# A change to a kernel

A Trainium2 kernel in raw Bass. Each change is traced through the code before it is run; then its result is given, and at the end why.

## The inputs

From the reference program:

~~~python
D_MODEL = 1024
BATCH = 1
SEQ = 1024
DEPTH = 2
DEC_BATCH = 8
DEC_SEQ = 1
PAST_LEN = 2048
PAGE_SIZE = 128
N_A = DEPTH // 2
N_B = DEPTH - N_A
GLA_HEADS = 4
GLA_DK = D_MODEL // 2 // GLA_HEADS
GLA_DV = (3 * D_MODEL // 4) // GLA_HEADS
GLA_QK = GLA_HEADS * GLA_DK
GLA_V = GLA_HEADS * GLA_DV
GLA_RANK = 16
GLA_TAU = 16.0
GLA_CHUNK = 64
HEAD_DIM = 64
DIL_KV_HEADS = 4
DIL_PAIRS = ((128, 1), (512, 4), (2048, 16))
N_GROUPS = len(DIL_PAIRS)
WIN_MAX = max(w for w, _ in DIL_PAIRS)
B_Q = N_GROUPS * DIL_KV_HEADS * HEAD_DIM
B_KV = DIL_KV_HEADS * HEAD_DIM
MEM_TOKENS = 256
MEM_HEADS = 4
MEM_Q = MEM_HEADS * HEAD_DIM
A_SPLITS = [GLA_QK, 2 * GLA_QK, 2 * GLA_QK + GLA_V, 2 * GLA_QK + 2 * GLA_V,
            2 * GLA_QK + 2 * GLA_V + GLA_RANK]
A_IN = 2 * GLA_QK + 2 * GLA_V + GLA_RANK + MEM_Q
A_OUT = GLA_V + MEM_Q
B_IN = B_Q + MEM_Q
B_OUT = B_KV + MEM_Q
D_FF = -(-8 * D_MODEL // (3 * 256)) * 256
ROPE_THETA = 10000.0
EPS = 1e-6
def setup_inputs(seed: int = 0) -> dict:
    key = jax.random.key(seed)
    ks = iter(jax.random.split(key, 32))
    def nrm(shape, scale):
        return jax.random.normal(next(ks), shape, jnp.float32) * scale
    def gain(shape):
        return 1.0 + nrm(shape, 0.05)
    win_rows = min(WIN_MAX, PAST_LEN)
    return {
        "x_prompt": nrm((BATCH, SEQ, D_MODEL), 1.0),
        "x_sample": nrm((DEC_BATCH, DEC_SEQ, D_MODEL), 1.0),
        "state_gla": nrm((N_A, DEC_BATCH, GLA_HEADS, GLA_DK, GLA_DV), 0.5),
        "cache_win_k": nrm((DEC_BATCH, win_rows, DIL_KV_HEADS, HEAD_DIM), 1.0),
        "cache_win_v": nrm((DEC_BATCH, win_rows, DIL_KV_HEADS, HEAD_DIM), 1.0),
        "cache_mem_k": nrm((DEPTH, DEC_BATCH, MEM_TOKENS, MEM_HEADS, HEAD_DIM), 1.0),
        "cache_mem_v": nrm((DEPTH, DEC_BATCH, MEM_TOKENS, MEM_HEADS, HEAD_DIM), 1.0),
        "mem_prompt": nrm((BATCH, MEM_TOKENS, D_MODEL), 1.0),
        "norm1": gain((DEPTH, D_MODEL)),
        "norm2": gain((DEPTH, D_MODEL)),
        "a_w_in": nrm((N_A, D_MODEL, A_IN), D_MODEL ** -0.5),
        "a_w_gate2": nrm((N_A, GLA_RANK, GLA_QK), GLA_RANK ** -0.5),
        "a_b_gate": nrm((N_A, GLA_QK), 0.1),
        "a_g_onorm": gain((N_A, GLA_DV)),
        "a_w_out": nrm((N_A, A_OUT, D_MODEL), A_OUT ** -0.5),
        "kv_norm": gain((D_MODEL,)),
        "w_kv": nrm((D_MODEL, 2 * B_KV), D_MODEL ** -0.5),
        "g_k": gain((HEAD_DIM,)),
        "b_w_in": nrm((N_B, D_MODEL, B_IN), D_MODEL ** -0.5),
        "b_g_q": gain((N_B, HEAD_DIM)),
        "b_w_out": nrm((N_B, B_OUT, D_MODEL), B_OUT ** -0.5),
        "mem_norm": gain((DEPTH, D_MODEL)),
        "w_mem_kv": nrm((DEPTH, D_MODEL, 2 * MEM_Q), D_MODEL ** -0.5),
        "g_mem_q": gain((DEPTH, HEAD_DIM)),
        "g_mem_k": gain((DEPTH, HEAD_DIM)),
        "w_ffn_gu": nrm((DEPTH, D_MODEL, 2 * D_FF), D_MODEL ** -0.5),
        "w_ffn_down": nrm((DEPTH, D_FF, D_MODEL), D_FF ** -0.5),
    }
def setup_inputs(seed=0):
    import zlib
    import numpy as np
    out = dict(_drawn_inputs(seed))
    spreads = {}
    factors = {'b_g_q': 8.0, 'g_mem_q': 8.0}
    for name, (base, spread) in spreads.items():
        noise = np.random.default_rng([zlib.crc32(name.encode()), seed]).standard_normal(out[name].shape)
        drawn = base * np.exp(spread * noise) if base else spread * noise
        out[name] = __import__('jax').numpy.asarray(drawn.astype(out[name].dtype))
    for name, factor in factors.items():
        out[name] = (out[name] * factor).astype(out[name].dtype)
    return out
~~~

## The kernel

This version passes the check below. Parts that the changes do not touch are left out, as marked.

~~~python
from contextlib import ExitStack
import numpy as np
import concourse.bass as bass
from concourse import mybir
F32 = mybir.dt.float32
F32R = mybir.dt.float32r
BF16 = mybir.dt.bfloat16
U8 = mybir.dt.uint8
ACT = mybir.ActivationFunctionType
ALU = mybir.AluOpType
AX = mybir.AxisListType
P = 128
D = 1024
KT = D // P
SEQ, NB = 1024, 8
T = SEQ + NB
CH = T // 3
NCH = 3
MEM = 256
HD = 64
# ... lines 21 to 30 left out
A_M, A_R, A_Q, A_K, A_V, A_G = range(0, 2), (2,), range(3, 7), range(7, 11), range(11, 17), range(17, 23)
NA_IN = 23
B_M, B_K, B_Q, B_V = range(0, 2), range(2, 4), range(4, 10), range(10, 12)
NB_IN = 12
NB_NORM = 30
U_MEM = 0
U_AIN = U_MEM + 8
U_AOUT = U_AIN + NA_IN
U_KV = U_AOUT + KT
U_BOUT = U_KV + NB_IN
NUNIT = U_BOUT + 4
# ... lines 42 to 71 left out
def last_added(order, c):
    return order.index((KT - 1 if c < NCH - 1 else KT - 2, c))
# ... lines 74 to 102 left out
    return out
def key_blocks(g, blk):
    before = {0: blk - 1 if blk >= 1 else None, 1: blk - 4 if blk >= 4 else None, 2: None}[g]
    return ([(before, True)] if before is not None else []) + [(blk, False)]
W_STEPS = [(0, range(0, 4), 0, False), (0, range(1, 4), 1, True), (2, range(0, 4), 0, False), (2, range(4, 8), 0, False),
           (1, range(0, 4), 0, False), (0, range(4, 8), 0, False), (0, range(4, 8), 1, True), (1, range(4, 8), 0, False), (1, range(4, 8), 4, True)]
W_OPENS = {0: (0,), 2: (1,)}
W_HALF = (5, 9)
MAX_ORDER = [(0, 0), (1, 0), (0, 1), (0, 2), (1, 1), (1, 2)]
NW = len(W_STEPS)
def trunk_program(nc, x_d, mem_d, w_d, gu_d, dn_d, cst_d, lvl_d, tri_d, gain_d, gate2_d, rope_d, state_d,
                  cmk_d, cmv_d, wink_d, winv_d,
                  y_d, gstate_d, sstate_d, kwin_d, vwin_d, mk_d, mv_d):
    ctx = ExitStack()
    with ctx:
        def at(name, shape, offset, dt=F32):
            return nc.alloc_sbuf_tensor_at(name, shape, dt, offset=offset)
        def bank(i):
            return ctx.enter_context(nc.psum_tensor(f"bank{i}", [P, 512], F32))
        def sem(name):
            return ctx.enter_context(nc.semaphore(name))
        ROW = T * 4
        O_W = 16512
        w_raw = at("w_raw", [P, WSLOT, 1024], O_W)
        w_hi = at("w_hi", [P, WSLOT, 1024], O_W + 12288, F32R)
        w_lo = at("w_lo", [P, WSLOT, 1024], O_W + 24576, F32R)
        O_X = O_W + 36864
        x_hi = at("x_hi", [P, KT, T], O_X, F32R)
        x_lo = at("x_lo", [P, KT, T], O_X + KT * ROW, F32R)
        O_H = O_X + 2 * KT * ROW
        h = at("h", [P, KT, T], O_H)
# ... lines 134 to 147 stand in the diff
        xt = at("xt", [P, KT, CH], O_L + 11008)
        mt = at("mt", [P, KT, MEM], O_L + 22016)
        mk_raw = at("mk_raw", [P, 2, 2, MEM], O_L + 30208)
        mv_raw = at("mv_raw", [P, 2, 2, MEM], O_L + 34304)
        mem_xt = at("mem_xt", [P, 2, KT, MEM], O_L + 38400)
        q_a = at("q_a", [P, H, T], O_L)
        k_a = at("k_a", [P, H, T], O_L + 4 * ROW)
        v_tok = at("v_tok", [P, NBLK, H * DV], O_L + 8 * ROW)
        o_a = at("o_a", [P, 6, T], O_L)
        O_V = O_L + 8 * ROW
        mq_a = at("mq_a", [P, 2, T], O_H)
        glr = at("glr", [16, T], O_H + 2 * ROW)
        ring = at("ring", [P, 2, T], O_H + 3 * ROW)
        vs_a = at("vs_a", [NB, H * DV], O_H + 5 * ROW)
        gate2 = at("gate2", [16, 512], O_H + 5 * ROW + 3072)
        lvl = at("lvl", [P, 8, P], O_H + 5 * ROW + 9376, U8)
        q_b = at("q_b", [P, 6, T], O_L)
        mq_b = at("mq_b", [P, 2, T], O_L + 6 * ROW)
        tok_b = at("tok_b", [P, 2, T], O_L + 8 * ROW)
        k_b = at("k_b", [P, 2, T], O_L + 10 * ROW)
        v_b = at("v_b", [P, 2, T], O_L + 12 * ROW)
        kp = at("kp", [P, 2, 2, SEQ], O_X)
        v3 = at("v3", [P, 3, NBLK, 6 * HD], O_X + 16384)
        m_row = at("m_row", [H, SEQ], O_X + 53248)
        nm_row = at("nm_row", [H, SEQ], O_X + 53248, F32R)
        sel = at("sel", [H, H, P], O_X + 57344, F32R)
        pw_blk = at("pw_blk", [P, 3, NB, 32], O_X + 59392)
        pd = at("pd", [P, 3, NWIN], O_X + 62464)
        o_sb = at("o_sb", [P, SEQ], O_L + 12 * ROW)
        o_rl = at("o_rl", [P, SEQ], O_L + 12 * ROW + 4096)
        pw = at("pw", [P, 2, 2, 4, P], O_C + 4416)
        mix_hi0 = at("mix_hi0", [P, 3, CH], O_L + 10 * ROW, F32R)
        mix_hi3 = at("mix_hi3", [P, 1, CH], O_C + 12608, F32R)
        mix_lo0 = at("mix_lo0", [P, 4, CH], O_X + 59392, F32R)
        m_col = at("m_col", [P, 3, H, NBLK], O_L + 14 * ROW + 64)
        tri_raw = at("tri_raw", [P, 5, P], O_C + 12608)
        tri = at("tri", [P, 5, P], O_C + 15168, BF16)
        rope = at("rope", [P, 2, T], O_L + 8 * ROW)
        mem_pr = [at("pr_a", [P, H, MEM], O_H + 5 * ROW + 5120), at("pr_b", [P, H, MEM], O_L + 12 * ROW)]
        mem_pt = [at("pt_a", [P, 2 * H, P], O_C + 12608), at("pt_b", [P, 2 * H, P], O_L + 13 * ROW)]
# ... lines 188 to 206 left out
        f_hi3 = at("f_hi3", [P, 512], O_C + 12608, F32R)
        f_lo3 = at("f_lo3", [P, 512], O_C + 14656, F32R)
        f_u = at("f_u", [P, 2, BT], O_C + 12608)
        f_t = at("f_t", [P, 2, BT], O_C + 14688)
# ... lines 211 to 222 left out
        t_in = [at(f"t_in{i}", [P, GT, 2, HT], o, F32R) for i, o in enumerate(T_AT)]
# ... lines 224 to 226 left out
        ets = [at(f"totals{i}", [P, NTOT], o) for i, o in enumerate((O_C + 12608, O_X, O_X + 4064, O_X + 53312))]
        g_rows = [at("g_rows", [P, 2, T], O_X + 20480), at("g_rows3", [P, 2, T], O_H + 3 * ROW)]
        s_accs = [at(f"s_acc{i}", [P, NBLK, P], o) for i, o in enumerate((O_X + 38976, O_X + 12288, O_X + 16384, O_H + 5 * ROW + 5120))]
# ... lines 230 to 245 left out
        gate_bufs = [(at("z_0", [P, T], O_H + 5 * ROW + 5120)[:], at("zt_0", [P, T], O_C + 12608)[:])] + [(z, zt[:]) for z in (ring[:, 0], ring[:, 1], at("z_3", [P, T], O_WS + 4096)[:])]
# ... lines 247 to 249 left out
        q_blks = [at("q_blk_a", [P, 2, NB, 32], O_WS + 20480), at("q_blk_b", [P, 2, NB, 32], O_C + 4416)]
        p_blks = [at("p_blk_a", [P, 2, NB, 32], O_WS + 22528), at("p_blk_b", [P, 2, NB, 32], O_C + 8512)]
        dps = [at("dp_a", [P, MEM], O_X + 47168), at("dp_b", [P, MEM], O_C + 3104)]
        dst4s = [at("dst4_a", [P, 4], O_S + 1024), at("dst4_b", [P, 4], O_H + 32768)]
        banks = [bank(i) for i in range(8)]
# ... lines 255 to 269 left out
        s_ev = sem("evacuated")
# ... lines 271 to 290 left out
        s_rope, s_rsw, s_rc, s_rs_ = (sem("rope_" + n) for n in ("landed", "swapped", "cos", "sin_and_sum"))
# ... lines 292 to 335 left out
        STEPS_A, STEPS_B, STEPS_AO = steps_of(NA_IN), steps_of(NB_IN), tiles_by_chunk(5)
# ... lines 337 to 348 left out
        def place_b(t, c):
            if (t, c) in STAGED:
                return stage[:, STAGED.index((t, c)) % NSTAGE]
            return dest_b(t)[0][:, chunk(c)]
        HEAD_B = [(place_b(t, c), dest_b(t)[1], c) for t, c in STEPS_B[:NB_NORM]]
        ROPE_B = [i for i, (t, c) in enumerate(STEPS_B[:NB_NORM]) if t not in B_M]
        ROPE_STAGED = [ROPE_B.index(STEPS_B.index(tc)) for tc in STAGED]
        HN_B = 10
        def rope_done(i):
            return HN_B + ROPE_B[i] + 1
        def ropes_before(n):
            return sum(1 for i in ROPE_B if i < n)
# ... lines 361 to 370 left out
        EV_KV = 8 + 3 * NA_IN
        EV_END = EV_KV + 3 * NB_IN
# ... lines 373 to 376 left out
        def own_columns(turned):
            return bass.AP(turned.tensor, turned.offset, [[512, P], [40, 4], [4, 2], [1, 4]])
# ... lines 379 to 403 left out
        def scored(unit, half):
            return 2 * GLA_ORDER.index(unit) + half + 1
# ... lines 406 to 410 left out
        def score_free(unit, half):
            k = GLA_SLOT[unit] + (half if isinstance(unit[0], str) else 0)
            if k < 4:
                return [(s_ev, 8 + 3 * NA_IN)] if k == 2 else [(s_cp, 1)] if k == 3 else []
# ... lines 415 to 461 left out
        def _(sp):
# ... lines 463 to 474 left out
            def load_unit(u):
                sp.wait_ge(s_wlo, u + 1 - WSLOT)
                sp.dma_start(w_raw[:, u % WSLOT], w_d[u]).then_inc(s_w[u % WSLOT], 16)
            load_unit(3)
            x_in(1)
            load_unit(4)
            load_unit(5)
            x_in(2)
            load_groups(2, U_AOUT // WSLOT + 1)
            load_unit(U_AOUT + 2)
# ... lines 485 to 524 left out
            for u in range(U_AOUT + 3, U_KV):
                load_unit(u)
            def ffn_loads(L, u_old):
# ... lines 528 to 563 left out
                down_load(1)
                for r in range(2):
                    sp.wait_ge(s_tst[r], stored_count(L, r, JFF - 2))
                sp.wait_ge(s_fp, last_pair(1))
                blocks_load(0, 0)
                blocks_load(0, 1)
                sp.wait_ge(s_fp, last_pair(2))
                sp.dma_start(h[:, 0:4], h_ffn[L][:, 0:4]).then_inc(s_hr, 16)
                sp.wait_ge(s_fp, last_pair(3))
                blocks_load(0, 2)
                down_load(2)
                sp.wait_ge(s_fp, last_pair(5))
                sp.dma_start(h[:, 4:8], h_ffn[L][:, 4:8]).then_inc(s_h, 16)
                sp.wait_ge(s_fp, last_pair(6))
                for i in range(3, 7):
                    blocks_load(0, i)
                down_load(3)
                sp.wait_ge(s_fp, odd_used(L, 24))
                blocks_load(1, 0)
                blocks_load(1, 1)
                for d in range(4, 8):
                    down_load(d)
                for i in range(2, 7):
                    blocks_load(1, i)
                blocks_load(2, 0)
                blocks_load(2, 1)
                for d in range(8, 12):
                    down_load(d)
                for i in range(2, 7):
                    blocks_load(2, i)
# ... lines 594 to 602 stand in the diff
        def _(pool):
            def split(s, landed, made, used):
                pool.wait_ge(s_w[s], landed)
                if used is not None:
                    pool.wait_ge(s_wused, used)
                nc.gpsimd.tensor_tensor(w_hi[:, s], w_raw[:, s], zero[:].broadcast_to([P, 1024]), ALU.add).then_inc(s_whi, 1)
                pool.wait_ge(s_whi, made)
                nc.gpsimd.tensor_tensor(w_lo[:, s], w_raw[:, s], w_hi[:, s].bitcast(F32), ALU.subtract).then_inc(s_wlo, 1)
            nc.gpsimd.memset(zero[:], 0.0).then_inc(s_zero, 1)
            pool.wait_ge(s_zero, 1)
            for u in range(W_BY_ACT):
                s = u % WSLOT
                pool.wait_ge(s_whi, u + 1)
                nc.gpsimd.tensor_tensor(w_lo[:, s], w_raw[:, s], w_hi[:, s].bitcast(F32), ALU.subtract).then_inc(s_wlo, 1)
            def split_unit(u):
                split(u % WSLOT, 16 * (u // WSLOT + 1), u + 1, u + 1 - WSLOT)
            G_GLA = (U_AOUT - 1) // WSLOT
            split_unit(W_BY_ACT)
            with pool.Fori((W_BY_ACT + 1) // WSLOT, G_GLA) as g:
                for s in range(WSLOT):
                    split(s, 16 * g + 16, WSLOT * g + (s + 1), WSLOT * g + (s + 1 - WSLOT))
            split_unit(U_AOUT - 1)
            def log_totals(hh):
                pool.wait_ge(s_la, hh + 1)
                for l in range(1, NLEV + 1):
                    low = (totals(hh, l - 1) if l >= 2 else gate_bufs[hh][0][:, 0:SEQ]).rearrange("p (n h) -> p n h", h=2)
                    if l >= 2:
                        pool.wait_ge(s_df, NLEV * hh + l - 1)
                    nc.gpsimd.tensor_tensor(totals(hh, l), low[:, :, 0], low[:, :, 1], ALU.add).then_inc(s_df, 1)
            log_totals(0)
# ... lines 633 to 664 left out
            with pool.Fori((U_AOUT + 2) // WSLOT, U_KV // WSLOT) as g:
# ... lines 666 to 731 left out
            def scaled(t):
                u = U_KV + t
# ... lines 734 to 736 left out
                nc.gpsimd.tensor_tensor(rows, rows, gain[:, g0:g0 + KT].unsqueeze(2).broadcast_to([P, KT, P]), ALU.mult).then_inc(s_wg, 1)
# ... lines 738 to 740 left out
            for t in range(NB_IN):
                u = U_KV + t
# ... lines 743 to 746 left out
            pool.wait_ge(s_wused, U_KV + NB_IN)
# ... lines 748 to 756 left out
            for u in range(U_BOUT, NUNIT):
# ... lines 758 to 761 left out
        def _(pe):
            def product(out, parts, middle=None, between=None):
                n = len(parts)
                for i, (wh, wl, xh, xl) in enumerate(parts):
# ... lines 766 to 792 left out
            def mem_tile(t):
# ... lines 794 to 800 left out
                if t >= 6:
                    pe.wait_ge(s_ev, t - 5)
# ... lines 803 to 815 left out
            def mem_attention(L, mq, n):
                if n in MEM_AT[L]:
                    i = MEM_AT[L].index(n)
# ... lines 819 to 829 left out
                if n - 2 in MEM_AT[L]:
                    a = NBLK * L + MEM_AT[L].index(n - 2)
# ... lines 832 to 836 left out
                if n - 4 in MEM_AT[L]:
                    i = MEM_AT[L].index(n - 4)
# ... lines 839 to 849 left out
            def step_product(u0, ev0, norm, n, t, c, between=None):
# ... lines 851 to 856 left out
                pe.wait_ge(s_ev, ev0 + max(n - 2, 0))
# ... lines 858 to 871 left out
            def diag_scores(hh):
                unit = ("diag", hh)
                for half in range(2):
                    if hh == 0 and half == 0:
                        pe.wait_ge(s_ev, 8 + 3 * (A_K[-1] + 1))
# ... lines 877 to 885 left out
            for n, (t, c) in enumerate(STEPS_A):
# ... lines 887 to 890 left out
                if n in MEM_TURN:
                    i = MEM_TURN.index(n)
# ... lines 893 to 898 left out
                if 0 <= i < 6:
                    pe.wait_ge(s_ev, 8 + 3 * (A_V[i] + 1))
# ... lines 901 to 1040 left out
            pe.wait_ge(s_ev, 8 + 3 * NA_IN - 1)
# ... lines 1042 to 1091 left out
            def tiles_product(order, u0, ready, free_sem, free0, nk=KT, per_unit=1, between=None, first_chunk=None):
                for n, (t, c) in enumerate(order):
# ... lines 1094 to 1100 left out
                    if first_chunk and c == 0:
                        parts = [(wh, wl, *first_chunk[k]) for k, (wh, wl, _, _) in enumerate(parts)]
# ... lines 1103 to 1118 left out
            def swiglu(L, norm, next_norm):
# ... lines 1120 to 1134 left out
                def pair(j, f, first=False):
# ... lines 1136 to 1145 left out
                    for s, (bk, opens, xh, xl) in enumerate(operands):
# ... lines 1147 to 1168 left out
                def down_odd(z):
                    for n, (m, c) in enumerate(down_order(z)):
# ... lines 1171 to 1195 left out
                def down_pair(q):
                    g, m = q // 4, q % 4
                    fu = FU0 + N_FU * L + 24 * (JFF - 1) + 12 * q
                    for s, (bk, opens) in enumerate(((X_BK, True), (Y_BK, True), (V_BK, True), (Z_BK, True), (X_BK, False), (Z_BK, False), (V_BK, False))):
# ... lines 1200 to 1219 left out
                                mm = pe.matmul(out, g_hl[:, s, 1, w], xh, start=False, stop=(k == GT - 1), skip_group_check=True)
                            mm.then_inc(s_fp, 1)
                for c in range(NCH):
                    gate_up(0, c)
                    gate_up(1, c)
                    if c == 0:
                        norm_sum(norm + 2, 2, CH)
                for c in range(NCH):
                    gate_up(2, c)
                    gate_up(3, c)
                for f in range(2):
                    pair(1, f, first=True)
                with pe.Fori(2, JFF) as j:
                    for f in range(2):
                        pair((j, 1, 0), f)
                down_odd(0)
                for q in range(NS):
                    down_pair(q)
                down_odd(1)
            swiglu(0, NORM_A2, NORM_KV)
            for n, (t, c) in enumerate(STEPS_B):
                if n < 3:
                    pe.wait_ge(s_down, ND - (3, 2, 5)[n])
                if n - 3 in ROPE_B:
                    pe.wait_ge(s_rc, ropes_before(n - 2))
                step_product(U_KV, EV_KV, NORM_KV, n, t, c)
                if n == 0:
                    pe.wait_ge(s_down, ND - 2)
                    norm_sum(NORM_KV + 1, HK, CH)
                if n == 2:
# ... lines 1250 to 1261 stand in the diff
                    mem_samples(1, SMP_PE.index(n))
            pe.wait_ge(s_ev, EV_END)
            pe.wait_ge(s_tri, 1)
            pe.wait_ge(s_hn, rope_done(-1))
            pe.wait_ge(s_ptk, 4 * NBLK)
            def keys_of(g, par, pair, blk):
                return tokens_of(k_b[par, pair], 0, blk) if g == 0 else kp[par, g - 1, pair, blk * P:(blk + 1) * P]
            def maxima_scores(i, pair, g):
                if g > 0:
                    pe.wait_ge(s_kp, 2 * g)
                per = 4 if g == 2 else 2
                for b in range(NBLK // per):
                    if g == 2:
                        masks = [(0, tri[:, 4:5].broadcast_to([P, 4, P]))]
                        pairs = [(4 * b + m, 4 * b + m) for m in range(4)]
                    else:
                        pairs, masks = [], []
                        for m, blk in enumerate(range(2 * b, 2 * b + 2)):
                            kbs = [kb for kb, _ in key_blocks(g, blk)]
                            pairs += [(blk, kb) for kb in (kbs if len(kbs) == 2 else kbs * 2)]
                            masks.append((2 * m, tri[:, 1:3] if len(kbs) == 2 else tri[:, 2:3].broadcast_to([P, 2, P])))
                    for x in range(2):
                        if i + x >= 4:
                            pe.wait_ge(s_m1, i + x - 3)
                        for m, mask in masks:
                            pe.matmul(banks[(i + x) % 4][:, m * P:m * P + mask.shape[1] * P], tri[:, 0], mask, start=(m == 0), stop=False,
                                      skip_group_check=True)
                    for m, (blk, kb) in enumerate(pairs):
                        for x in range(2):
                            mm = pe.matmul(banks[(i + x) % 4][:, m * P:(m + 1) * P], q_b[halves_of[x], 2 * g + pair, blk * P:(blk + 1) * P],
# ... lines 1292 to 1350 left out
            for x, (pair, g) in enumerate(MAX_ORDER):
# ... lines 1352 to 1376 left out
            def key_scores(pair, w):
# ... lines 1378 to 1390 left out
                for m, blk in enumerate(qs):
# ... lines 1392 to 1395 left out
            def value_products(pair, w):
# ... lines 1397 to 1406 left out
                for x in range(2):
                    for m, blk in enumerate(qs):
# ... lines 1409 to 1438 left out
        def _(act):
            act.dma_start(mt[:, HK:KT], mem_d[:, HK:KT]).then_inc(s_mem[1], 16)
            act.dma_start(cst[:], cst_d).then_inc(s_cst, 16)
            act.dma_start(gain[:], gain_d).then_inc(s_gain, 16)
            nc.scalar.preload_act_table_set("natural_log_exp_and_others")
            def rstd_of(bank_, out, scale, log_sem, exp_sem, n):
                nc.scalar.activation(out, bank_, ACT.Ln, scale=scale, bias=EPS).then_inc(log_sem, 1)
                act.wait_ge(log_sem, n + 1)
                nc.scalar.activation(out, out, ACT.Exp, scale=-0.5).then_inc(exp_sem, 1)
# ... lines 1448 to 1455 left out
            def unit_hi(u):
# ... lines 1457 to 1459 left out
                nc.scalar.activation(w_hi[:, u % WSLOT], w_raw[:, u % WSLOT], ACT.Copy).then_inc(s_whi, 1)
# ... lines 1461 to 1463 left out
            def norm_hi_half(n, dst, half, src=xt):
                act.wait_ge(s_xt, norm_half(n, half))
                k = slice(HK * half, HK * (half + 1))
                nc.scalar.activation(dst[:, k], src[:, k], ACT.Copy).then_inc(s_hi, 1)
# ... lines 1468 to 1470 left out
            def residual_out(to, c, rows):
                act.dma_start(to[:, rows, chunk(c)], h[:, rows, chunk(c)]).then_inc(s_hs[c], 16)
# ... lines 1473 to 1485 left out
            for half in range(2):
                act.wait_ge(s_mx0, half + 1)
                k = slice(HK * half, HK * (half + 1))
                nc.scalar.activation(x_hi[:, k, T - 2 * MEM:T - MEM], mem_xt[:, 0, k], ACT.Copy).then_inc(s_mh0, 1)
            unit_hi(2)
            chunk_square(0, 0)
            for t in range(8):
# ... lines 1493 to 1495 left out
                nc.scalar.activation(dst, banks[t % 6][:, 0:MEM], ACT.Copy).then_inc(s_ev, 1)
                unit_hi(t + WSLOT)
                if t == 0:
                    chunk_square(0, 1)
                    act.wait_ge(s_xt, 1)
                    nc.scalar.activation(x_hi[:, :, T - MEM:T], mem_xt[:, 1], ACT.Copy).then_inc(s_hi, 1)
# ... lines 1502 to 1509 left out
            act.wait_ge(s_ev, 8)
            act.dma_start(mv_d, mv_raw[:]).then_inc(s_out, 16)
            def mem_attention(L, n):
                if n in MEM_AT[L]:
                    a = NBLK * L + MEM_AT[L].index(n)
                    act.wait_ge(s_nb, a + 1)
                    for par in range(2):
                        for r in range(2):
                            j = 2 * par + r
                            head = banks[3 + par][:, r * MEM:(r + 1) * MEM]
                            op = nc.scalar.activation(head, head, ACT.Exp,
                                                      scale=HD ** -0.5, bias=nbias[:, j:j + 1], accum_out=psums[:, j:j + 1])
                    op.then_inc(s_pe, 1)
                if n - 2 in MEM_AT[L]:
                    a = NBLK * L + MEM_AT[L].index(n - 2)
# ... lines 1525 to 1527 left out
                    for b in range(2):
                        op = nc.scalar.activation(mem_pt[L][:, 4 * b:4 * b + 4], banks[3 + b][:].rearrange("p (j m) -> p j m", j=4), ACT.Copy)
                        op.then_inc(s_ptk, 1)
            def mem_samples(L, part):
                bk, dp, dst4, p_blk = mem_bk, dps[L], dst4s[L], p_blks[L]
                if part == 0:
                    act.wait_ge(s_dnb, 2 * L + 2)
                    nc.scalar.activation(dp[:], bk, ACT.Exp, scale=HD ** -0.5, bias=dst4[:, 1:2], accum_out=dst4[:, 2:3]).then_inc(s_dpe, 1)
                if part == 1:
                    act.wait_ge(s_dpt, L + 1)
                    for kt in range(2):
                        nc.scalar.activation(own_blocks(p_blk[:, kt], 2 * NB * 32), own_columns(bk[:, kt * P:(kt + 1) * P]), ACT.Copy).then_inc(s_dptk, 1)
            def gates(hh, part):
                z, temp = gate_bufs[hh]
                for c in range(NCH if part == 0 else 0):
# ... lines 1543 to 1548 left out
                    nc.scalar.activation(z[:, chunk(c)], banks[(3 if hh == 0 else 4) + c][:, 0:CH], ACT.Identity,
                                         bias=gain[:, G_BIAS + hh:G_BIAS + hh + 1]).then_inc(s_zb, 1)
                if part == 1 and hh >= 2:
                    act.wait_ge(s_la, hh)
                if part == 1:
# ... lines 1554 to 1556 left out
                    nc.scalar.activation(temp, temp, ACT.Exp, scale=-1.0).then_inc(s_zt, 1)
# ... lines 1558 to 1560 left out
            def decays(hh):
                act.wait_ge(s_df, NLEV * (hh + 1))
                nc.scalar.activation(totals(hh, 0), gate_bufs[hh][0][:, 0:SEQ], ACT.Exp, scale=1.0 / TAU)
                nc.scalar.activation(ets[hh][:], ets[hh][:], ACT.Exp, scale=1.0 / TAU).then_inc(s_ex, 1)
            def sample_queries():
                act.wait_ge(s_qz, 2)
                for t in range(2):
                    for par in range(2):
                        blk = q_blks[0][halves_of[par], t]
                        diag = bass.AP(blk.tensor, blk.offset + 2 * t + par, [[2 * NB * 32, HD], [36, NB]])
                        nc.scalar.activation(diag, mq_a[halves_of[par], t, SEQ:T], ACT.Copy).then_inc(s_qb, 1)
            def sample_decay(hh):
                act.wait_ge(s_la, hh + 1)
                nc.scalar.activation(a_smp[:, hh], gate_bufs[hh][0][:, SEQ:T], ACT.Exp, scale=1.0 / TAU).then_inc(s_as, 1)
            for n, (t, c) in enumerate(STEPS_A):
                rows, scale = P, 1.0
                if t in A_Q:
                    dst, scale = q_a[:, t - A_Q[0], chunk(c)], float(P) ** -0.5
# ... lines 1579 to 1596 left out
                nc.scalar.activation(dst, banks[n % 3][0:rows, 0:CH], ACT.Silu if t in A_G else ACT.Copy, scale=scale).then_inc(s_ev, 1)
                if n < len(HEAD_A):
                    if HN_MK + n >= 4:
                        act.wait_ge(s_ev, 8 + n + 1)
# ... lines 1601 to 1623 left out
                if t in A_G and c == NCH - 1:
                    act.wait_ge(s_ev, 8 + 3 * (t + 1))
# ... lines 1626 to 1628 left out
            act.wait_ge(s_ev, 8 + 3 * NA_IN)
            nc.scalar.preload_act_table_set("natural_log_exp_and_others")
            def keys_kept(hh):
# ... lines 1632 to 1635 left out
                for b in range(2):
                    act.wait_ge(s_ss, scored(("turn", hh), b))
                    nc.scalar.activation(k_tok[:, 4 * b:4 * b + 4], score_bank(("turn", hh), b)[:].rearrange("p (j m) -> p j m", j=4), ACT.Copy).then_inc(s_kt, 1)
            def outs_normed(hh, half):
# ... lines 1640 to 1650 left out
                nc.scalar.activation(rs, ss, ACT.Ln, scale=1.0 / DV, bias=EPS).then_inc(s_orm, 1)
                act.wait_ge(s_orm, k + 2)
                nc.scalar.activation(rs, rs, ACT.Exp, scale=-0.5).then_inc(s_orm, 1)
                act.wait_ge(s_orm, k + 3)
                for b in range(4):
                    op = nc.scalar.activation(o_toks[hh // 3][:, 4 * half + b], out(b), ACT.Copy, scale=rs[:, b:b + 1])
                op.then_inc(s_osc, 1)
            def sample_kept(r):
# ... lines 1659 to 1662 left out
                nc.scalar.activation(o_st[:, 1, r:r + 1], o_st[:, 0, r:r + 1], ACT.Ln, scale=1.0 / DV, bias=EPS).then_inc(s_sst, 1)
                act.wait_ge(s_sst, 4 * r + 2)
                nc.scalar.activation(o_st[:, 1, r:r + 1], o_st[:, 1, r:r + 1], ACT.Exp, scale=-0.5).then_inc(s_sst, 1)
                act.wait_ge(s_sst, 4 * r + 3)
                nc.scalar.activation(v_one[:, r * DV:(r + 1) * DV], out, ACT.Copy, scale=o_st[:, 1, r:r + 1]).then_inc(s_sst, 1)
            for hh in range(H):
                for l in range(NLEV + 1):
                    if hh == 0:
                        if l == 0:
                            gates(1, 0)
                        if l == 1:
# ... lines 1674 to 1676 left out
                            nc.scalar.activation(v_one[:, 0:512], banks[4][:], ACT.Copy).then_inc(s_sxk, 1)
                            nc.scalar.activation(v_one[:, 512:768], banks[5][:, 0:256], ACT.Copy).then_inc(s_sxk, 1)
# ... lines 1679 to 1681 left out
                        if l == 3:
                            act.wait_ge(s_sx, SX_KEYS)
                            for i in range(2):
                                nc.scalar.activation(k_one[:, 2 * i:2 * i + 2].rearrange("p h m d -> p (h m d)"), banks[4 + i][:], ACT.Copy).then_inc(s_sxk, 1)
# ... lines 1686 to 1715 left out
            def mix_hi(rows, cols, src):
                return nc.scalar.activation(x_hi[:, rows, cols], src, ACT.Copy)
# ... lines 1718 to 1743 left out
            def residual_squares(L, order, norm, between):
                for n, (t, c) in enumerate(order):
# ... lines 1746 to 1765 left out
            def ffn_unit_hi(L, u):
# ... lines 1767 to 1769 left out
                if u < 3:
                    op = nc.scalar.activation(f_hl[:, 2 * u:2 * u + 2, 0], f_raw[:, u].rearrange("p (s n) -> p s n", s=2), ACT.Copy)
                else:
                    nc.scalar.activation(f_hl[:, 6, 0], f_raw[:, 3, 0:512], ACT.Copy)
                    op = nc.scalar.activation(f_hi3[:], f_raw[:, 3, 512:1024], ACT.Copy)
# ... lines 1775 to 1777 left out
            def swiglu(L):
# ... lines 1779 to 1784 left out
                def t_hi(i, raw, into, src):
                    act.wait_ge(s_traw, TRAW0 + NT_SUM * L + raw)
                    nc.scalar.activation(into, src, ACT.Copy).then_inc(s_thi, 1)
# ... lines 1788 to 1790 left out
                def weights_hi(j, f, s, first=False):
# ... lines 1792 to 1802 left out
                    nc.scalar.activation(f_hl[:, s, 0], src, ACT.Copy).then_inc(s_fhi, 1)
# ... lines 1804 to 1827 left out
                def block_hi(j, odd, n):
# ... lines 1829 to 1834 left out
                    nc.scalar.activation(t_his[r][:], block_at(odd, T_ORDER[n]), ACT.Copy).then_inc(s_thi, 1)
# ... lines 1836 to 1842 left out
                def hid_hi_made(odd, n, free):
                    act.wait_ge(*free)
                    act.wait_ge(s_hid, N_HID * (L + 1) - (8 if odd else 0))
                    for k in range(2):
                        nc.scalar.activation(hid_hi[odd][:, k], hid_j[odd][:, k], ACT.Copy).then_inc(s_hh, 1)
# ... lines 1848 to 1900 left out
                def down_hi(n, wait, into, src):
                    act.wait_ge(*wait)
                    nc.scalar.activation(into, src, ACT.Copy).then_inc(s_dhi, 1)
# ... lines 1904 to 1908 left out
                    act.wait_ge(s_fw[r], FW0 + 16 * (FWN[r] * L + JFF + q // 2 + 2))
                    n = GT * P
                    for s in range(7):
                        if s in (0, 4, 5):
                            src = d_raw[:, r, {0: 0, 4: n, 5: 3 * n}[s]:{0: 0, 4: n, 5: 3 * n}[s] + n]
                        else:
                            act.wait_ge(s_fsum, NSUM * L + 8 * (JFF - 1) + 4 * q + {1: 2, 2: 1, 3: 3, 6: 4}[s])
                            src = g_sum[:] if s == 1 else g_hl_raw[:, s, 1]
                        down_hi(2 + 7 * q + s, (s_fp, down_used(L, q - 1, s)) if q else (s_fp, odd_used(L, 24 if s == 6 else 12)), g_hl[:, s, 0], src)
                    if q == 9:
                        hid_hi_made(0, 2, (s_fp, down_used(L, 7, 1)))
                for u in range(2):
                    act.wait_ge(s_fw[u], FW0 + 16 * (FWN[u] * L + JFF + 8))
                    down_hi(2 + 7 * NS + u, (s_fp, down_used(L, NS - 1, 2) if u else down_used(L, 7, 1)), z_hl[u][:, 0], d_raw[:, u, 0:1024])
            def norm_square(c, halves_=range(2)):
                for half in halves_:
                    act.wait_ge(s_down, ND - 24 + KT * c + HK * (half + 1))
                    act.wait_ge(s_sum, NORM_KV + c)
                    k = slice(HK * half, HK * (half + 1))
                    nc.scalar.activation(sq[:, k], h[:, k, chunk(c)], ACT.Square).then_inc(s_sq, 1)
            swiglu(0)
            norm_square(0)
            residual_out(h_spill, 0, slice(0, KT))
            norm_rstd(NORM_KV, CH)
            norm_square(1, [0])
            norm_hi_half(NORM_KV, x_hi[:, :, chunk(0)], 0, h[:, :, chunk(0)])
            norm_hi_half(NORM_KV, x_hi[:, :, chunk(0)], 1, h[:, :, chunk(0)])
            norm_square(1, [1])
            residual_out(h_spill, 1, slice(0, KT))
            def kept(n):
                t, c = STEPS_B[n]
# ... lines 1940 to 1948 stand in the diff
                    if n < NB_NORM:
                        act.wait_ge(s_ev, EV_KV + n + 1)
                        head_square(HN_B + n, HEAD_B[n][0])
            kept(0)
            norm_rstd(NORM_KV + 1, CH)
            norm_square(2)
            residual_out(h_spill, 2, slice(0, KT))
            norm_hi(NORM_KV + 1, x_hi[:, :, chunk(1)], h[:, :, chunk(1)])
            act.dma_start(rope[:], rope_d).then_inc(s_rope, 16)
            for n in range(3 * NB_IN):
                if n >= 1:
                    kept(n)
                if n == 2:
                    norm_rstd(NORM_KV + 2, CH)
                if 1 <= n <= NB_NORM:
                    head_rstd(HN_B + n - 1, CH)
                if n == 2:
                    norm_hi(NORM_KV + 2, x_hi[:, :, chunk(2)], h[:, :, chunk(2)])
                if n == 6:
                    act.wait_ge(s_lo, norm_half(NORM_KV + 2, 1))
                    act.dma_start(cks[1][:], cmk_d[1]).then_inc(s_cache, 16)
                    act.dma_start(cvs[1][0][:], cmv_d[1, :, 0]).then_inc(s_cache, 16)
                mem_attention(1, n)
                if n == CV_AT:
                    act.wait_ge(s_dsc, 2)
                    act.dma_start(cvs[1][1][:], cmv_d[1, :, 1]).then_inc(s_cache, 16)
                if n in SMP_ACT:
                    mem_samples(1, SMP_ACT.index(n))
                if n == NB_NORM + 2:
                    act.wait_ge(s_hn, HN_B + NB_NORM)
# ... lines 1979 to 1981 left out
            act.wait_ge(s_wused, U_KV + NB_IN)
            act.wait_ge(s_ev, EV_END)
# ... lines 1984 to 1989 left out
            nc.scalar.activation(pd[:], banks[6][:, 0:3 * NWIN].rearrange("p (g m) -> p g m", g=3), ACT.Exp, scale=HD ** -0.5,
# ... lines 1991 to 1993 left out
            for g in range(3):
                nc.scalar.activation(own_blocks(pw_blk[:, g], 3 * NB * 32), own_columns(banks[7][:, g * P:(g + 1) * P]), ACT.Copy).then_inc(s_dptk_, 1)
            for i in range(12):
                g, b = i // 4, i % 4
                act.wait_ge(s_v3t, i + 1)
                nc.scalar.activation(v3[:, g, 2 * b:2 * b + 2].rearrange("p n (t x e) -> p (n t) x e", t=2, e=HD)[:, :, 0::2],
                                     banks[4 + i % 2][:].rearrange("p (n x e) -> p n x e", n=4, e=HD), ACT.Copy).then_inc(s_v3, 1)
            def sums_copied(pair, b):
# ... lines 2002 to 2006 left out
                for x in range(2):
                    nc.scalar.activation(o_rl[halves_of[x], 512 * b:512 * b + 512], banks[4 + 2 * x + b][halves_of[1 - x]], ACT.Copy).then_inc(s_wl, 1)
            for i in range(2 * NW):
# ... lines 2010 to 2014 left out
                for x in range(2):
                    nc.scalar.activation(pw[:, i % 2, x, 0:n], banks[2 * (i % 2) + x][:, 0:n * P].rearrange("p (n m) -> p n m", n=n), ACT.Exp,
                                         scale=HD ** -0.5).then_inc(s_we, 1)
# ... lines 2018 to 2025 left out
            nc.scalar.activation(mix_hi0[:, 0:2], tok_b[:, :, chunk(0)], ACT.Copy).then_inc(s_chi, 1)
            nc.scalar.activation(mix_hi0[:, 2:3], mq_b[:, 0:1, chunk(0)], ACT.Copy)
            nc.scalar.activation(mix_hi3[:], mq_b[:, 1:2, chunk(0)], ACT.Copy).then_inc(s_chi, 1)
            for c in (1, 2):
                nc.scalar.activation(x_hi[:, 2:4, chunk(c)], mq_b[:, :, chunk(c)], ACT.Copy).then_inc(s_chi, 1)
            sums_copied(1, 1)
            for c in (1, 2):
                act.wait_ge(s_wod, 3 + c)
                nc.scalar.activation(x_hi[:, 0:2, chunk(c)], tok_b[:, :, chunk(c)], ACT.Copy).then_inc(s_chi, 1)
# ... lines 2035 to 2043 left out
        def _(dve):
# ... lines 2045 to 2053 left out
            def norm_apply(n, src, g0, dst, done=s_xt):
                w = src.shape[2]
                dve.wait_ge(s_rs, n + 1)
                for k in range(KT):
                    op = nc.vector.scalar_tensor_tensor(out=dst[:, k], in0=src[:, k], scalar=gain[:, g0 + k:g0 + k + 1],
# ... lines 2059 to 2078 left out
            def head_apply(i, src, g, dst):
                dve.wait_ge(s_hrs, i + 1)
                nc.vector.scalar_tensor_tensor(out=dst, in0=src, scalar=gain[:, g:g + 1], in1=banks[6][:, 0:src.shape[1]],
# ... lines 2082 to 2098 left out
            def mem_attention(L, mq, n):
                if n in MEM_AT[L]:
                    a = NBLK * L + MEM_AT[L].index(n)
# ... lines 2102 to 2110 left out
                if n - 1 in MEM_AT[L]:
                    a = NBLK * L + MEM_AT[L].index(n - 1)
# ... lines 2113 to 2124 left out
                if n - 4 in MEM_AT[L]:
                    i = MEM_AT[L].index(n - 4)
# ... lines 2127 to 2132 left out
            for n in range(3 * NA_IN):
# ... lines 2134 to 2146 left out
                if n in MEM_TURN:
                    i = MEM_TURN.index(n)
# ... lines 2149 to 2235 left out
            def outs_gated(hh, half):
# ... lines 2237 to 2241 left out
                nc.vector.scalar_tensor_tensor(out=o_a[:, hh, cols], in0=banks[4 + 2 * half][:], scalar=gain[:, G_ON:G_ON + 1],
                                               in1=g[:, 0, cols], op0=ALU.mult, op1=ALU.mult)
                nc.vector.scalar_tensor_tensor(out=o_a[rows, 4 + hh // 2, cols], in0=banks[5 + 2 * half][rows], scalar=gain[rows, G_ON + 1:G_ON + 2],
                                               in1=g[rows, 1, cols], op0=ALU.mult, op1=ALU.mult).then_inc(s_y, 1)
            dve.wait_ge(s_ev, 8 + 3 * (A_K[-1] + 1))
# ... lines 2247 to 2283 left out
            for c in range(NCH):
# ... lines 2285 to 2289 left out
                if c == 1:
                    dve.wait_ge(s_sx, SX_OUTS)
                    dve.wait_ge(s_gsmp, 48)
                    for rows, bk, g0 in ((slice(0, 4), banks[1], G_ON), (slice(4, 6), banks[2], G_ON + 1)):
                        n = rows.stop - rows.start
                        for j in range(4):
                            op = nc.vector.scalar_tensor_tensor(out=o_a[:, rows, SEQ + j:T:4],
                                                                in0=bk[:, 0:n * P].rearrange("p (n m) -> p n m", n=n)[:, :, 32 * j:32 * j + 2],
                                                                scalar=gain[:, g0:g0 + 1], in1=g_smp[:, rows, j::4], op0=ALU.mult, op1=ALU.mult)
# ... lines 2299 to 2304 left out
            def add_residual(L, order, mm0, u0, per_unit, norm, g0, between):
                n_added = added_before(order, 3 * KT)
                mm = 0
                def square_added(m):
# ... lines 2309 to 2313 left out
                    if t > 1:
                        dve.wait_ge(s_tacc, n_added * L + added_before(order, order.index((t - 1, c)) + 1))
# ... lines 2316 to 2336 left out
            def swiglu(L, last_norm):
# ... lines 2338 to 2352 left out
                dve.wait_ge(s_wused, (U_KV, NUNIT)[L])
# ... lines 2354 to 2469 left out
                def down_odd(z):
                    base = ND * L + (24 + 8 * NS if z else 0)
                    for n, (m, c) in enumerate(down_order(z)):
# ... lines 2473 to 2547 left out
                nc.vector.tensor_tensor(x_lo[:, k, chunk(c)], h[:, k, chunk(c)], x_hi[:, k, chunk(c)].bitcast(F32), ALU.subtract).then_inc(s_lo, 1)
            def norm_in_last_step(n):
                if n == KT - 1:
                    fold(SQ_KV, NORM_KV, CH)
                if n == KT + 6:
                    wide_apply(NORM_KV, 0)
                if n == 2 * KT + 3:
                    lo_half(NORM_KV, 0, 0)
                if n == 2 * KT + 5:
                    lo_half(NORM_KV, 0, 1)
            swiglu(0, norm_in_last_step)
            half_fold(SQ_KV + 1)
            wide_apply(NORM_KV + 1, 1)
            lo_in_place(NORM_KV + 1, 1)
            half_fold(SQ_KV + 2)
            dve.wait_ge(s_rope, 16)
            for n in range(3 * NB_IN):
                if n == 3:
                    wide_apply(NORM_KV + 2, 2)
                    lo_in_place(NORM_KV + 2, 2)
                if n in ROPE_B:
                    x, g, c = HEAD_B[n]
                    i = ROPE_B.index(n)
                    dve.wait_ge(s_hsq, HN_B + n + 1)
                    if i in ROPE_STAGED:
                        j = ROPE_STAGED.index(i)
                        if j >= NSTAGE:
                            dve.wait_ge(s_hn, rope_done(ROPE_STAGED[j - NSTAGE]))
                    nc.vector.scalar_tensor_tensor(out=x, in0=banks[n % 3][:, 0:CH], scalar=gain[:, g:g + 1], in1=rope[:, 0, chunk(c)],
                                                   op0=ALU.mult, op1=ALU.mult).then_inc(s_rc, 1)
# ... lines 2578 to 2585 stand in the diff
                    nc.vector.tensor_tensor(x, x, turned, ALU.add).then_inc(s_rs_, 1)
                    dve.wait_ge(s_hrs, HN_B + n)
                    dve.wait_ge(s_rs_, 2 * i + 2)
                    if i in ROPE_STAGED:
                        t = STAGED[ROPE_STAGED.index(i)][0]
                        for into, of in turned_pieces(q_b[:, t - B_Q[0]], (t - B_Q[0]) // 2, c):
                            op = nc.vector.tensor_tensor(into, of(x), of(root), ALU.mult)
                        op.then_inc(s_hn, 1)
                    else:
                        nc.vector.tensor_tensor(x, x, root, ALU.mult).then_inc(s_hn, 1)
                elif 1 <= n <= NB_NORM:
                    x, g, c = HEAD_B[n - 1]
                    head_apply(HN_B + n - 1, x, g, x)
                mem_attention(1, mq_b, n)
                if n in SMP_DVE:
                    if n == SMP_DVE[0]:
                        dve.wait_ge(s_hn, HN_B + 8)
                    mem_samples(1, mq_b, SMP_DVE.index(n))
                if n == NB_NORM + 3:
                    dve.wait_ge(s_hn, rope_done(-1))
                    nc.vector.memset(qw_blk[:], 0.0).then_inc(s_wqb, 1)
                    dve.wait_ge(s_wqb, 1)
                    for g in range(3):
                        for t2 in range(2):
                            for par in range(2):
                                v = qw_blk[halves_of[par], g, t2]
                                diag = bass.AP(v.tensor, v.offset + 2 * t2 + par, [[3 * 2 * NB * 32, HD], [36, NB]])
                                nc.vector.tensor_copy(diag, q_b[halves_of[par], 2 * g + t2, SEQ:T]).then_inc(s_wqb, 1)
            dve.wait_ge(s_tri_in, 16)
            nc.vector.tensor_copy(tri[:], tri_raw[:]).then_inc(s_tri, 1)
            dve.wait_ge(s_wused, U_KV + NB_IN)
# ... lines 2617 to 2654 left out
            for x, (pair, g) in enumerate(MAX_ORDER):
# ... lines 2656 to 2732 left out
def _constants():
# ... lines 2734 to 2737 left out
    swap = (i[:, None] == (i[None, :] ^ 32)) * 1.0
# ... lines 2739 to 2741 left out
    cst = np.concatenate([ident, np.ones((P, P)), head, swap, smp, smp_head], axis=1).astype(np.float32)
    lvl = []
    for s in (1, 2, 4, 8, 16, 32, 64):
        same = (i[:, None] // (2 * s)) == (i[None, :] // (2 * s))
        lvl.append(same & (i[:, None] % (2 * s) < s) & (i[None, :] % (2 * s) >= s))
    lvl.append(np.eye(P, dtype=bool))
    lvl = np.stack(lvl, 1).astype(np.uint8)
    ge = i[None, :] >= i[:, None]
    no = -1e30
# ... lines 2751 to 2759 left out
    return cst, lvl, tri, rope
# ... lines 2761 to 2769 left out
    order = [x for j in range(JFF) for x in (g[2 * j], g[2 * j + 1], u[2 * j], u[2 * j + 1])]
# ... lines 2771 to 2774 left out
    return np.stack(order), np.stack([quarters(g, m) for g in range(NS // 4) for m in range(4)])
def _rows(a):
    return a.T.reshape(-1, P, a.shape[0]).transpose(1, 0, 2)
def kernel(x_prompt, x_sample, state_gla, cache_win_k, cache_win_v, cache_mem_k, cache_mem_v, mem_prompt,
# ... lines 2779 to 2790 left out
    cst, lvl, tri, rope = _constants()
# ... lines 2792 to 2800 left out
    assert weights.shape == (NUNIT, P, 1024)
# ... lines 2802 to 2812 left out
    arrays = dict(x=x, mem=_rows(mem_prompt[0]), w=weights, gu=np.concatenate([ffn[0][0], ffn[1][0]]), dn=np.concatenate([ffn[0][1], ffn[1][1]]), cst=cst, lvl=lvl, tri=tri, gain=gains, gate2=a_w_gate2[0],
# ... lines 2814 to 2829 left out
~~~

## The check

Each version is built for the chip and then run in the instruction-level simulator with its race detector on. The run must end, and the outputs must be finite and agree with the reference within bounds. A version can fail by a data race, a semaphore race, a deadlock, NaN or inf, wrong values, a read of memory that it has not written, or a refusal by the build. The simulator fills memory that was never written with NaN and refuses most reads of bytes that still belong to an earlier tile.

## Change 1, to the kernel above

~~~diff
--- before.py
+++ after.py
@@ -134,14 +134,14 @@
         O_C = O_H + KT * ROW
         cst = at("cst", [P, NCST], O_C)
         ident, ones, head_ones = cst[:, 0:128], cst[:, 128:256], cst[:, 256:384]
-        swap = cst[:, 384:512]
         smp_col = cst[:, 512:520]
         smp_head = cst[:, 520:776].rearrange("p (t m) -> p t m", t=2)
         gain = at("gain", [P, NG], O_C + 4128)
         mk_t = at("mk_t", [P, 2, 2, MEM], O_C + 4416)
         mv_t = at("mv_t", [P, 2, 2, MEM], O_C + 8512)
         hsq = at("hsq", [P, 2, CH], O_C + 12608)
-        turn_in = at("turn_in", [P, 2, CH], O_C + 15360)
+        turn_in = at("turn_in", [P, CH], O_C + 15360)
+        turned_rows = at("turned_rows", [P, CH], O_C + 16736)
         zero = at("zero", [P, 1], O_C + 18112)
         O_L = O_C + 18144
         sq = at("sq", [P, KT, CH], O_L)
@@ -594,9 +594,21 @@
                 for d in range(12, 16):
                     down_load(d)
             ffn_loads(0, U_KV)
-            for u in range(U_KV, NUNIT):
+            for u in range(U_KV, U_KV + 6):
                 if u < U_KV + WSLOT:
                     sp.wait_ge(s_dlo, DLO0 + NDOWN - (1 if u == U_KV else 0))
+                load_unit(u)
+            KV_LOADS = (8, 9, 10, 13, 16, 19, 22, 25, 28)
+            for i, n in enumerate(ROPE_B):
+                sp.wait_ge(s_ev, EV_KV + n + 1)
+                if i:
+                    sp.wait_ge(s_rs_, 2 * i)
+                for quarter_ in range(4):
+                    to, of = 32 * quarter_, 32 * (quarter_ ^ 1)
+                    sp.dma_start(turned_rows[to:to + 32], turn_in[of:of + 32]).then_inc(s_rsw, 16)
+                if n in KV_LOADS:
+                    load_unit(U_KV + 6 + KV_LOADS.index(n))
+            for u in range(U_KV + 6 + len(KV_LOADS), NUNIT):
                 load_unit(u)
             ffn_loads(1, NUNIT)
         @block.gpsimd
@@ -1250,12 +1262,6 @@
                     norm_sum(NORM_KV + 2, HK, CH)
                 if 1 <= n <= NB_NORM:
                     head_sum(HN_B + n - 1, CH)
-                if n - 1 in ROPE_B:
-                    i = ROPE_B.index(n - 1)
-                    pe.wait_ge(s_ev, EV_KV + n)
-                    if i:
-                        pe.wait_ge(s_rs_, 2 * i)
-                    pe.matmul(banks[7][:, 0:CH], swap, turn_in[:, i % 2], start=True, stop=True).then_inc(s_rsw, 1)
                 mem_attention(1, mq_b, n)
                 if n in SMP_PE:
                     pe.wait_ge(s_hn, rope_done(-1))
@@ -1940,9 +1946,9 @@
                 tile_ready(act, MM_KV, U_KV, t, c)
                 if n in ROPE_B:
                     i, g = ROPE_B.index(n), HEAD_B[n][1]
-                    if i >= 2:
-                        act.wait_ge(s_rsw, i - 1)
-                    nc.scalar.activation(turn_in[:, i % 2], banks[n % 3][:, 0:CH], ACT.Copy, scale=gain[:, g:g + 1]).then_inc(s_ev, 1)
+                    if i >= 1:
+                        act.wait_ge(s_rsw, 64 * i)
+                    nc.scalar.activation(turn_in[:], banks[n % 3][:, 0:CH], ACT.Copy, scale=gain[:, g:g + 1]).then_inc(s_ev, 1)
                     head_square(HN_B + n, banks[n % 3][:, 0:CH])
                 else:
                     nc.scalar.activation(place_b(t, c), banks[n % 3][:, 0:CH], ACT.Copy).then_inc(s_ev, 1)
@@ -2578,8 +2584,8 @@
                 if n - 1 in ROPE_B:
                     x, g, c = HEAD_B[n - 1]
                     i = ROPE_B.index(n - 1)
-                    turned, root = banks[7][:, 0:CH], banks[6][:, 0:CH]
-                    dve.wait_ge(s_rsw, i + 1)
+                    turned, root = turned_rows[:], banks[6][:, 0:CH]
+                    dve.wait_ge(s_rsw, 64 * (i + 1))
                     nc.vector.tensor_tensor(turned, turned, rope[:, 1, chunk(c)], ALU.mult).then_inc(s_rs_, 1)
                     dve.wait_ge(s_rc, i + 1)
                     dve.wait_ge(s_rs_, 2 * i + 1)
~~~

### Trace

**Step 1. Hunks in order.**
- Names: `swap` is dropped. `turn_in` becomes `[P, CH]` at O_C+15360, and `turned_rows` `[P, CH]` is new at O_C+16736.
- SP: units U_KV to U_KV+5 load first. Then each rope step gets four SBUF-to-SBUF DMAs on `s_rsw`, with nine unit loads interleaved by `KV_LOADS`. One range of loads follows.
- PE: the swap matmul into bank 7 goes, with its waits on `s_ev` and `s_rs_`.
- ACT: a single `turn_in`, guarded by `s_rsw >= 64*i`.
- DVE: `turned` is `turned_rows`, guarded by `s_rsw >= 64*(i+1)`.

**Step 2. Bytes.** CH = 1032/3 = 344, so a row is 1376 bytes. `turn_in` covers O_C+15360 to 16736 and `turned_rows` 16736 to 18112, where `zero` starts. The old double buffer covered exactly the same span, so no growth occurs. `hsq` ends at 12608+2752 = 15360, clear of both.

**Step 3. Do aliases of this span still hold live data?** `f_t` starts at 14688. With BT = T // 4 = 258, it ends at 16752, which is 16 bytes into `turned_rows`. `f_lo3` ends at 16704, `pt_a` at 16704 and `zt_0` at 16736, so none of these reaches it. The first DMA write follows `s_ev >= EV_KV+n+1` for the first rope step. That evacuation follows the PE product, which follows the `s_down` waits for the last residual additions of DVE, after the swiglu temporaries were consumed. Afterwards `tri` (15168 to 16448) overwrites part of `turn_in`. DVE writes it after its own final wait on `s_rsw`, so the last DMA reads have landed. Lines 211 to 222 are left out and may name other tenants.

**Step 4. Values.** The old matmul used `swap[k, m] = (k == m ^ 32)`, so output partition m took input m^32. For quarter 0 the DMA writes rows 0:32 from 32:64; quarter 1 writes 32:64 from 0:32; quarters 2 and 3 exchange 64:96 and 96:128. That is m^32, on fp32 without a cast, so an SP DMA is legal. All 128 partitions are written before DVE reads them. The gain scale is still applied by ACT beforehand.

**Step 5. Can `s_rsw` reach a count with bytes missing?** The Trainium skill's DMA page says that only the full 16 per DMA proves landing, and that transfers sharing a semaphore can fill one another's counts. Rope i adds 64. DMAs for i+1 are issued only after ACT's evacuation i+1, which first waits for `64 * (i + 1)`, the whole of 0 to i. Thus 64, 128 and so on are reachable only with every DMA of the group finished. The order of the four DMAs does not matter: their destinations are disjoint and their sources are only read. With 24 ropes, the last wait is 1536 = 24*64.

**Step 6. Reuse of the two buffers.**
- `turn_in`: ACT at i=1 waits for 64, at i=12 for 768, at i=23 for 1472. Each covers all reads of the previous contents.
- `turned_rows`: SP at i waits `s_rs_ >= 2*i`. DVE increments it once on the in-place multiply and once on the add that reads `turned`. For i=1 the value is 2, after both operations of rope 0; for i=23 it is 46. The last increment is on the final read of `turned`, so the next DMA cannot overwrite it early.
- DVE's in-place multiply waits for the DMA total, and its add waits for `2*i+1`.

**Step 7. Is `ROPE_B` compatible with `KV_LOADS`?** Tiles 0 to 9 over three chunks give 30 steps, less 6 of `B_M`, so 24 ropes. The body of `steps_of` is left out. DVE waits `HN_B + 8` before the memory samples, which fits an opening (0,0),(1,0),(2,0),(0,1)… with ropes at 2, 5, 8, 9 to 29. A tile-major order would give 6 to 29. Either contains 8, 9, 10, 13, 16, 19, 22, 25 and 28. Units: 6+9 = 15, leaving one, and NUNIT-U_KV = 12+4 = 16, so none is skipped or loaded twice.

**Step 8. Does a load block the ropes for ever?** WSLOT = 12288/4096 = 3. `load_unit(U_KV+k)` waits for the split of unit k-3, and that split waits for PE's use of unit k-6.
- First: k=6 after rope step 8 needs unit 0 used, finished by step 6 in the interleaved order. k=7 needs unit 1 (step 7), k=8 needs unit 2 (step 8).
- Middle: k=9 at n=13 needs unit 3, used by step 11. k=11 at n=19 needs unit 5, step 17.
- Last: k=14 at n=28 needs unit 8, step 26, and the split of unit 11, loaded at n=19.
Each use is at or before an `s_ev` count SP has already passed. Each load also comes early enough: unit 6 is issued at n=8 and needed at 18, unit 9 at 13 and needed at 27, unit 11 at 19 and needed at 33. The first loop keeps the `s_dlo` wait for its first three units. The trailing unit 15 waits for the split of unit 12, after all rope DMAs are issued, as in the old order of loads.

**Step 9. Is there a cycle of SP, ACT and DVE?** Take n=9 and 10 (i=3, 4). ACT 9 waits for the rope DMAs of n=8, which need rope 5 finished; DVE did that in iteration 6. DVE iteration 9 performs its first product after ACT's square 9, then finishes rope 8. The DMAs of n=9 need rope 8 finished. ACT 10 needs those DMAs, and DVE's wait for square 10 comes only in iteration 10. Each wait looks backward. The final rope, n=29, finishes in DVE iteration 30 with SP waiting for 46, from rope 28.

**Step 10. Removed PE waits.** They were `s_ev >= EV_KV+n` and `s_rs_ >= 2*i`. The second guarded bank 7, no longer written here. For product banks, step n still waits for `ev0+n-2` and, after a rope, for `s_rc`. That DVE product itself followed `s_hsq`, so ACT's evacuation and square of bank (n-3)%3 are both finished. Bank 6 depends on waits inside `head_sum`, which are left out; the removed block came after that call.

**Step 11. DVE operands.** The multiply now reads `turned_rows` and `rope`, and the add reads `x` and `turned_rows`, all starting at partition 0. The cross-quadrant SBUF pair hazard is therefore absent. The final root product still reads just one PSUM tensor.

**Step 12. Forecast.** No printed line yields a fault. The riskiest access is the next DMA into `turned_rows`, closed by `sp.wait_ge(s_rs_, 2 * i)`. The reuse of `turn_in` is closed by `act.wait_ge(s_rsw, 64 * i)`. Residual risk lies in left-out waits that may have leaned on PE's removed ones, and in unseen aliases or uses of `swap`. The version is expected to pass.

Verdict before the run: it passes the check (chance of passing: 84 in 100).

### Result

The version passed the check. It also gave the right result on a Trainium2 chip.

## Why change 1 passed

A near version failed with a data race:

~~~text
RaceCondition: Single-core race (core 0)
WRITE(w_raw_49) without proper synchronization with prior op WRITE(w_raw_49) that updates w_landed1 to 240, but this WRITE only waited on w_landed1 >= 224. Both are SDMA packets (numbered per (queue, engine) ring, over the whole run, in the order their producers registered them): prior is packets on HWDGE queue of SP (qSPDynamicHW) engines 0,1,2,3,4,5,6,7,8,9,10,11,12,13,14,15 (#150 on engine 0); current is packets on HWDGE queue of SP (qSPDynamicHW) engines 0,1,2,3,4,5,6,7,8,9,10,11,12,13,14,15 (#156 on engine 0): same ring (engine 0), but no packet from #150 up to (not including) #156 carrie [cut]
[cut]
~~~

From that version to this one:

~~~diff
--- before.py
+++ after.py
@@ -599,4 +599,5 @@
                     sp.wait_ge(s_dlo, DLO0 + NDOWN - (1 if u == U_KV else 0))
                 load_unit(u)
+            KV_LOADS = (8, 9, 10, 13, 16, 19, 22, 25, 28)
             for i, n in enumerate(ROPE_B):
                 sp.wait_ge(s_ev, EV_KV + n + 1)
@@ -606,7 +607,7 @@
                     to, of = 32 * quarter_, 32 * (quarter_ ^ 1)
                     sp.dma_start(turned_rows[to:to + 32], turn_in[of:of + 32]).then_inc(s_rsw, 16)
-                if n % 3 == 2:
-                    load_unit(U_KV + n // 3 + 4)
-            for u in range(U_KV + (ROPE_B[-1] + 1) // 3 + 4, NUNIT):
+                if n in KV_LOADS:
+                    load_unit(U_KV + 6 + KV_LOADS.index(n))
+            for u in range(U_KV + 6 + len(KV_LOADS), NUNIT):
                 load_unit(u)
             ffn_loads(1, NUNIT)
~~~

The easiest break is unit loading moved among the rope steps. `range(U_KV, U_KV + 6)` covers offsets 0 to 5; the nine `KV_LOADS` steps continue through `load_unit(U_KV + 6 + KV_LOADS.index(n))` with offsets 6 to 14, and the last loop loads 15. With U_KV = 39 and NUNIT = 55, these are sixteen units, each once.

The near version's `if n % 3 == 2` also fires at rope step 2 and loads U_KV + 2 // 3 + 4 = 43, which the first loop had already loaded. Unit 43 is slot 1, the fifteenth load there, so its landing raises `w_landed1` to 15*16 = 240. The duplicate's `sp.wait_ge(s_wlo, u + 1 - WSLOT)` proves only unit 40 split, hence 224: exactly the message's two numbers. The Trainium skill's DMA page says that sharing a queue does not order two DMAs; only a wait for the first one's full completion count does. Step 5 would repeat unit 44 (not run).

The half exchange itself holds by four waits: SP's `sp.wait_ge(s_ev, EV_KV + n + 1)` before its DMAs read `turn_in`, SP's `sp.wait_ge(s_rs_, 2 * i)` before overwriting `turned_rows`, ACT's `act.wait_ge(s_rsw, 64 * i)` before overwriting `turn_in`, and DVE's `64 * (i + 1)` before reading.

The trace in hindsight. The forecast was right. Step 7 decided it: "none is skipped or loaded twice" is the property the near version lacks. Steps 5 and 6 closed the buffer reuse. Step 3 has one false phrase, "the `s_down` waits for the last residual additions": the printed PE waits are ND-3, ND-2 and ND-5 for the first three steps and ND-2 before `norm_sum`, never ND, and the last use of `f_t` is not printed. Steps 7 and 8 rest on the left-out `steps_of`; the message confirms a rope at step 2, since only that step repeats unit 43. Steps 3 and 10 also lean on omitted lines. The pass settles unseen aliases, uses of `swap` and bank 6 for the simulator's run.

To carry over. When loads into a slot ring are moved into another loop under a condition, list the units each loop issues from its first firing step, and check that each appears once, because the slot wait covers only the previous tenant and not a duplicate still in flight.
